# A change to a kernel

A Trainium2 kernel in raw Bass. Each change is traced through the code before it is run; then its result is given, and at the end why.

## The inputs

From the reference program:

~~~python
D_MODEL = 1024
BATCH = 1
SEQ = 512
DEPTH = 2
N_A_LAYERS = DEPTH // 2
N_B_LAYERS = DEPTH - N_A_LAYERS
PLE_DIM = 256
NORM_EPS = 1e-6
DN_HEADS = 8
DN_DK = 128
DN_DV = 128
DN_CONV = 4
DN_CHUNK = 64
DN_QK = DN_HEADS * DN_DK
DN_V = DN_HEADS * DN_DV
DN_IN = 2 * DN_QK + 2 * DN_V + 2 * DN_HEADS
DIL_CONFIGS = ((128, 1), (512, 4), (2048, 16))
N_ATT_GROUPS = len(DIL_CONFIGS)
HEAD_DIM = 128
Q_PER_GROUP = 4
KV_PER_GROUP = 2
Q_REP = Q_PER_GROUP // KV_PER_GROUP
ATT_BLOCK = 128
ALIBI_MAX = 8.0
Q_WIDTH = N_ATT_GROUPS * Q_PER_GROUP * HEAD_DIM
KV_WIDTH = N_ATT_GROUPS * 2 * KV_PER_GROUP * HEAD_DIM
ATT_OUT = Q_PER_GROUP * HEAD_DIM
MOE_GROUPS = 4
MOE_EXPERTS_PER_GROUP = 8
MOE_EXPERTS = MOE_GROUPS * MOE_EXPERTS_PER_GROUP
MOE_TOPK = 2
MOE_HIDDEN = 512
MOE_BLOCK = 128
kernel_name = 'yoco_deltanet_dilated_hmoe'
~~~

The reference program's inputs, by name, type and shape:

~~~text
x: float32 [1, 512, 1024]
p: float32 [2, 1, 512, 256]
a_norm: float32 [1, 1024]
a_w_in: float32 [1, 1024, 4112]
a_conv: float32 [1, 4, 3072]
a_A_log: float32 [1, 8]
a_dt_bias: float32 [1, 8]
a_o_norm: float32 [1, 128]
a_w_out: float32 [1, 1024, 1024]
kv_norm: float32 [1024]
w_kv: float32 [1024, 1536]
k_norm: float32 [3, 128]
b_norm: float32 [1, 1024]
b_w_q: float32 [1, 1024, 1536]
b_q_norm: float32 [1, 3, 128]
b_w_out: float32 [1, 512, 1024]
ffn_norm: float32 [2, 1024]
w_router_group: float32 [2, 1024, 4]
b_router_group: float32 [2, 4]
w_router_expert: float32 [2, 1024, 32]
b_router_expert: float32 [2, 32]
w1: float32 [2, 32, 1024, 512]
w3: float32 [2, 32, 1024, 512]
w2: float32 [2, 32, 512, 1024]
ple_norm: float32 [2, 1024]
w_ple_gate: float32 [2, 1024, 1024]
w_ple_proj: float32 [2, 256, 1024]
~~~

## The kernel

This version passes the check below. Parts that the changes do not touch are left out, as marked.

~~~python
from contextlib import ExitStack
import concourse.bass as bass
from concourse import mybir
import numpy as np
F32 = mybir.dt.float32
BF16 = mybir.dt.bfloat16
F32R = mybir.dt.float32r
I32 = mybir.dt.int32
ACT = mybir.ActivationFunctionType
ALU = mybir.AluOpType
AX = mybir.AxisListType
P = 128
D = 1024
SEQ = 512
NT = SEQ // P
DC = D // P
HALF = 512
EPS = 1e-6
PLE = 256
HEADS, DK = 8, 128
CONV = 4
QKV = 3 * HEADS * DK
GROUPS, QPG, KVPG, HD = 3, 4, 2, 128
# ... lines 24 to 33 left out
RING = 6
# ... lines 35 to 50 left out
class Ring:
    def __init__(self, buf, landed):
        self.buf, self.landed = buf, landed
        self.free, self.takes = [None] * RING, [0] * RING
    def load(self, sp, slot, dst, src):
        if self.free[slot]:
            sp.wait_ge(*self.free[slot])
        sp.dma_start(dst, src).then_inc(self.landed[slot], 16)
    def arrived(self, pe, slot, i=0):
        pe.wait_ge(self.landed[slot], (self.takes[slot] + 1 + i) * 16)
    def taken(self, slot, sem, value):
        self.takes[slot] += 1
        self.free[slot] = (sem, value)
    def flat(self, slot, n=4096):
        return self.buf[:, slot, 0:n]
# ... lines 66 to 77 left out
def slot_memory(k, slot):
    if slot < RING:
        return k.ring[:, slot, :]
    return k.ring2[:, slot - RING, :] if slot < RING + 2 else k.ring3[:, slot - RING - 2, :]
def pieces_in_slot(slot):
    return (PAIRS * PIECES - 1 - slot) // SLOTS_IN_RING + 1
def load_expert_pair(k, layer, pair, load):
    for m, w in enumerate((k.w1, k.w3, k.w2)):
        for half in range(2):
            load(2 * m + half, w[layer, half][bass.ds(pair, 1), :, :].rearrange("q p x -> (q p) x"))
def prefetch_experts(sp, k, layer, slots=range(RING)):
# ... lines 89 to 99 stand in the diff
        if piece == m:
            sp.dma_start(slot_memory(k, piece_slot(1, m)[0]), src).then_inc(k.landed_more[m], 16)
    sp.wait_ge(*dead)
    load_expert_pair(k, layer, 1, load)
def gate(k, layer, half):
    w = (k.ring3[:, 0, :], k.R.flat(GATE))[half].rearrange("p (c n) -> p c n", c=DC)
    return w, k.w_gate[layer].rearrange("(p c) n -> p c n", c=DC)[:, :, half * HALF:(half + 1) * HALF]
# ... lines 107 to 126 left out
def norm_scalar_rows(act, k, s, arrived=None, tiles=range(0, NT, 2)):
    for t in tiles:
        if arrived:
            act.wait_ge(*arrived[t])
# ... lines 131 to 145 left out
def norm_vector_rows(dve, k, s, arrived=None, tiles=range(1, NT, 2)):
    for t in tiles:
        if arrived:
            dve.wait_ge(*arrived[t])
# ... lines 150 to 153 left out
    dve.tensor_scalar(k.var[:, :], k.ss[:, :], 1.0 / D, EPS, ALU.mult, ALU.add).then_inc(s.var, 1)
# ... lines 155 to 164 left out
def variance(dve, k, s, by_scalar, by_vector):
    dve.wait_ge(s.ss_odd, by_vector)
    dve.wait_ge(s.ss, by_scalar)
    dve.tensor_scalar(k.var[:, :], k.ss[:, :], 1.0 / D, EPS, ALU.mult, ALU.add).then_inc(s.var, 1)
# ... lines 169 to 223 left out
def input_vector(dve, k, g):
    for a in range(NT // PAIR):
# ... lines 226 to 231 left out
        dve.tensor_scalar(k.var[:, t:t + PAIR], k.ss[:, t:t + PAIR], 1.0 / D, EPS, ALU.mult, ALU.add).then_inc(g.var, 1)
# ... lines 233 to 279 left out
def gates_pool(pool, k, g):
# ... lines 281 to 283 left out
    for j in range(1, PARTS):
        if j > 1:
            pool.wait_ge(g.folds, j - 1)
        pool.tensor_tensor(k.folded[:, :], first, k.ident[:, part_of(j)], ALU.add).then_inc(g.folds, 1)
# ... lines 288 to 347 left out
OUT_BANKS = (0, 1, 5, 6, 3, 4, 2, 7)
# ... lines 349 to 354 left out
def load_half_head(k, h, what):
    half = k.R.flat(what).rearrange("p (b x) -> p b x", b=2)[:, h % 2, :]
    return half, k.w_heads[h, what]
def delta_semaphores(k):
    s = Net()
# ... lines 360 to 372 stand in the diff
    return s
def invert_blocks(pool, k, s, g):
    part = slice(64 * g, 64 * (g + 1))
    L = k.Lb[part, :].rearrange("p (i j) -> p i j", i=BLOCK)
    T = k.Tb[part, :].rearrange("p (i j) -> p i j", i=BLOCK)
# ... lines 378 to 392 left out
def delta(k, loads, following):
    g = gate_semaphores(k)
    done, added = k.sem("dn_done"), k.sem("dn_added")
    s = delta_semaphores(k)
    R = k.R
    bank = k.bank
# ... lines 399 to 407 left out
    low, high = slice(0, P // 2), slice(P // 2, P)
    sides = ((slice(0, P), slice(0, P)), (low, high))
    with nc_block(k) as block:
        @block.tensor
        def _(pe):
            def queries_keys(h):
                pe.wait_ge(s.qk_landed[h % 2], 16 * (h // 2 + 1))
                w = load_half_head(k, h, 0)[0].rearrange("p (c j n) -> p c j n", c=DC, j=2)
                for j in range(2):
                    if h:
                        pe.wait_ge(s.conv, 2 * h - 1 + j)
                    for c in range(DC):
# ... lines 420 to 422 left out
                        if c == DC - 1:
                            m.then_inc(s.proj_qk, 1)
                        yield
            def values_gates(h):
                pe.wait_ge(s.vz_landed[h % 2], 16 * (h // 2 + 1))
                w = load_half_head(k, h, 1)[0].rearrange("p (c j n) -> p c j n", c=DC, j=2)
                for j in range(2):
# ... lines 430 to 433 left out
                    for c in range(DC):
                        m = pe.matmul(bank[j][:, :], w[:, c, j, :], k.xnT[:, c, :], start=(c == 0), stop=(c == DC - 1))
                        if c == DC - 1:
                            m.then_inc(s.proj_vz, 1)
# ... lines 438 to 446 stand in the diff
                pe.wait_ge(s.conv_v, HEADS)
                yield from unit(0, range(HEADS - 2))
                pe.wait_ge(s.sil_z, HEADS)
                yield from unit(1, range(HEADS - 2))
                pe.wait_ge(s.og, HEADS - 1)
                for u in range(2):
                    yield from unit(u, (HEADS - 2,))
                pe.wait_ge(s.Ts, HEADS)
                yield from unit(2, range(HEADS - 1))
                pe.wait_ge(s.nW, HEADS)
# ... lines 457 to 460 left out
            def keys(h, rest):
                q, kk = k.qk[:, h % 2, 0, :], k.qk[:, h % 2, 1, :]
                take(rest, DC)
                for j in range(2):
                    if h == 0 and j == 0:
                        pe.wait_ge(g.cb, 1)
                    pe.wait_ge(s.low, 2 * h + j + 1)
# ... lines 468 to 487 left out
            def squares_of(h):
                pe.wait_ge(s.olow, h + 1)
                wait(pe, s.ln_o, h)
                sum_of_squares(pe, k, bank[2], 0).then_inc(s.oss, 1)
            def recur(h, rest):
# ... lines 493 to 501 left out
                for l in range(JOINS):
# ... lines 503 to 511 left out
                    if l:
                        for t in range(NT):
                            last = pe.transpose(bank[5][low, t * P // 2:(t + 1) * P // 2], V[low, t, low], k.ident[low, low])
                        last.then_inc(s.Z, 1)
# ... lines 516 to 519 left out
                    if l:
                        pe.wait_ge(s.Ts, h + 1)
# ... lines 522 to 530 left out
                last.then_inc(s.W, 1)
                wait(pe, s.og, h)
                for t in range(NT):
                    last = pe.matmul(tile(bank[3], t), V[:, t, :], k.vb[:, t, :], start=True, stop=(t == 0),
                                     skip_group_check=True)
                    if t:
                        pe.wait_ge(s.nW, h + 1)
                        pe.wait_ge(s.St, 3 * h + t)
# ... lines 539 to 542 left out
                    pe.wait_ge(s.us, 4 * h + t + 1)
                    if t < NT - 1:
                        pe.matmul(tile(bank[4], t), k.kd[:, t, :], k.us[:, t, :], start=True,
                                  stop=True).then_inc(s.dS, 1)
# ... lines 547 to 569 left out
                recur(h, values_gates(h + 1))
            rest = early_units()
            recur(HEADS - 1, rest)
# ... lines 573 to 579 stand in the diff
            pe.wait_ge(s.og, HEADS)
            for u in range(2 * NT):
                for last in unit(u, (HEADS - 1,) if u <= EARLY else range(HEADS)):
                    pass
# ... lines 584 to 592 stand in the diff
                which, h = at
                tap = lambda n: k.conv_w[:, which, h * CONV + n:h * CONV + n + 1]
                dve.wait_ge(*arrived)
                dve.tensor_scalar(out, x[:, :], tap(CONV - 1), None, ALU.mult).then_inc(s.cstep, 1)
                for n in range(1, CONV):
                    dve.wait_ge(s.cstep, stepped + n)
                    ins = dve.scalar_tensor_tensor(out[:, n:], x[:, 0:SEQ - n], tap(CONV - 1 - n), out[:, n:],
                                                   ALU.mult, ALU.add)
# ... lines 601 to 609 left out
            def keys(h):
# ... lines 611 to 613 left out
                for j in range(2):
                    dve.wait_ge(s.sq, 2 * h + j + 1)
                    low_square(dve, k, k.sqr[:, j, :], j).then_inc(s.low, 1)
# ... lines 617 to 646 left out
            def low_output(h):
                dve.wait_ge(s.osq, h + 1)
                low_square(dve, k, k.osq[:, :], 0).then_inc(s.olow, 1)
            def tokens(h):
                wait(dve, s.X, JOINS * h)
                wait(dve, s.W, h)
                wait(dve, s.dS, 3 * h)
# ... lines 654 to 665 left out
            def outputs(h):
                dve.wait_ge(s.rn_o, h + 1)
                dve.scalar_tensor_tensor(k.og[:, :], bank[7][:, :], k.g_o[:, 0:1], k.rnorm[:, 2, :], ALU.mult,
                                         ALU.mult).then_inc(s.og_step, 1)
                dve.wait_ge(s.og_step, h + 1)
                dve.tensor_tensor(k.oT[:, h, :], k.og[:, :], k.vz[:, h % 2, 1, :], ALU.mult).then_inc(s.og, 1)
            def recur(h):
                T, V = k.T[:, h % 2, :, :], k.V[:, h % 2, :, :]
                for l in range(JOINS):
# ... lines 675 to 681 left out
                    else:
                        dve.wait_ge(s.Z, h + 1)
                        dve.tensor_copy(T[low, :, low], bank[5][low, 0:NT * P // 2].rearrange("p (t n) -> p t n", t=NT)).then_inc(
# ... lines 685 to 692 left out
                for t in range(NT - 1):
                    dve.wait_ge(s.dS, 3 * h + t + 1)
                    new, old = k.state[:, t % 2, :], k.state[:, (t - 1) % 2, :]
                    if t == 0:
                        dve.tensor_copy(new, tile(bank[4], 0)).then_inc(s.St, 1)
                    else:
                        dve.wait_ge(s.St, 3 * h + t)
                        dve.scalar_tensor_tensor(new, old, head_of(k.eGlast, h)[:, t:t + 1], tile(bank[4], t),
                                                 ALU.mult, ALU.add).then_inc(s.St, 1)
# ... lines 702 to 720 left out
            for u in range(2 * NT):
                dve.wait_ge(done, u + 1)
                out = k.H[:, u % NT, u // NT * HALF:(u // NT + 1) * HALF]
                dve.tensor_tensor(out, out, bank[OUT_BANKS[u]][:, :], ALU.add).then_inc(added, 1)
        @block.scalar
        def _(act):
# ... lines 727 to 737 left out
            def silu_vz(h):
                if h >= 2:
                    act.wait_ge(s.v_turned, h - 1)
                    act.wait_ge(s.og, h - 1)
                act.wait_ge(s.conv_v, h + 1)
                act.activation(k.vz[:, h % 2, 0, :], k.cv[:, 2, :], ACT.Silu).then_inc(s.sil_v, 1)
                act.wait_ge(s.proj_vz, 2 * h + 2)
                act.activation(k.vz[:, h % 2, 1, :], bank[1][:, :], ACT.Silu).then_inc(s.sil_z, 1)
# ... lines 746 to 764 left out
            def root(h):
                act.wait_ge(s.oss, h + 1)
                act.activation(k.rnorm[:, 2, :], bank[2][:, :], ACT.Ln, bias=k.eps[:, 0:1],
                               scale=1.0 / DK).then_inc(s.ln_o, 1)
                act.wait_ge(s.ln_o, h + 1)
                act.activation(k.rnorm[:, 2, :], k.rnorm[:, 2, :], ACT.Exp, scale=-0.5).then_inc(s.rn_o, 1)
            def recur(h):
                if h:
                    root(h - 1)
                act.wait_ge(s.W, h + 1)
                act.activation(k.nWT[:, :], bank[6][:, :], ACT.Copy, scale=-1.0).then_inc(s.nW, 1)
                for t in range(NT):
                    act.wait_ge(s.u, 4 * h + t + 1)
                    act.activation(k.us[:, t, :], tile(bank[3], t), ACT.Copy).then_inc(s.us, 1)
                act.wait_ge(s.o, h + 1)
                act.activation(k.sq_high[:, 0, :], bank[7][:, :], ACT.Square)
                act.activation(k.osq[:, :], bank[7][:, :], ACT.Square).then_inc(s.osq, 1)
# ... lines 782 to 794 left out
        def _(pool):
            gates_pool(pool, k, g)
            pool.memset(k.Tb[:, :], 0.0).then_inc(s.init, 1)
            pool.wait_ge(s.init, 1)
            pool.memset(k.Tb[:, 0:BLOCK * BLOCK:BLOCK + 1], 1.0).then_inc(s.init, 1)
# ... lines 800 to 802 left out
        def _(sp):
            per = P // BLOCK
            def weights(h, what):
                landed = (s.qk_landed, s.vz_landed)[what]
                if h >= 2:
                    sp.wait_ge((s.proj_qk, s.proj_vz)[what], 2 * (h - 1))
                dst, src = load_half_head(k, h, what)
                sp.dma_start(dst, src).then_inc(landed[h % 2], 16)
# ... lines 811 to 816 left out
            def gather(group):
                sp.wait_ge(s.exported, 16 * per * GROUP * (group + 1))
                sp.dma_start(k.Lb[64 * group:64 * (group + 1), :], k.L_blocks[group]).then_inc(s.blocks, 16)
            def scatter(group):
                sp.wait_ge(s.flipped, group + 1)
                for which, src in ((0, k.Tb), (1, k.Lb)):
                    for r in range(per):
# ... lines 824 to 827 left out
                        sp.dma_start(out, src[at:at + 16, :].rearrange("p (i j) -> p i j", i=BLOCK)).then_inc(s.returned, 16)
            def inverse(h):
                if h % GROUP == 0:
                    sp.wait_ge(s.returned, 16 * 2 * per * (h // GROUP + 1))
                if h >= 2:
                    sp.wait_ge(s.u, 4 * (h - 1))
# ... lines 834 to 843 stand in the diff
                for which in range(2):
                    sp.dma_start(k.inverses[which, h].rearrange("t i n -> i t n"),
                                 four(k.zeros[:, :])).then_inc(s.zeroed, 16)
            weights(2, 0)
            for h in range(HEADS - 1):
                export(h)
                if h + 3 < HEADS:
# ... lines 851 to 857 stand in the diff
            inverse(1)
            export(HEADS - 1)
            gather(1)
            for h in range(2, HEADS):
                weights(h, 1)
# ... lines 863 to 870 stand in the diff
    s = norm_semaphores(k, tag)
    (s.proj, s.sq, s.sums, s.ln, s.rn, s.out, s.scaled, s.vproj, s.v, s.xh, s.xh_odd, s.xq, s.low) = (
        k.sem(f"{tag}_{name}") for name in
        ("proj", "sq", "sums", "ln", "rn", "out", "scaled", "vproj", "v", "xh", "xh_odd", "xq", "low"))
    return s
def attend_semaphores(k):
    s = Net()
    (s.S, s.biased, s.peak, s.exp, s.inv, s.prob, s.turned, s.PTa, s.PTb, s.O, s.out, s.dist, s.w_out, s.done,
     s.added) = (
# ... lines 880 to 883 left out
def square(act, k, s, n, bank):
    act.wait_ge(s.proj, n + 1)
# ... lines 886 to 889 left out
def low_head(pool, k, s, n):
    pool.wait_ge(s.sq, n + 1)
    low_square(pool, k, k.sqr[:, n % 2, :], n % 2).then_inc(s.low, 1)
# ... lines 893 to 907 left out
        out, bank, rnorm = in_residues(out), residues(bank[:, :]), residues(rnorm)
    else:
        bank = bank[:, :]
    dve.scalar_tensor_tensor(out, bank, gain, rnorm, ALU.mult, ALU.mult).then_inc(s.out, 1)
class Keys:
    def __init__(self, k, s):
        self.k, self.s = k, s
        self.heads = GROUPS * KVPG
# ... lines 916 to 919 left out
    def tensor(self, pe):
        k, s, bank = self.k, self.s, self.k.bank
        def sums(j):
            pe.wait_ge(s.low, j + 1)
# ... lines 924 to 942 left out
        for j in range(KVPG):
            project(j, slice(AHEAD * P, SEQ)).then_inc(s.proj, 1)
        sums(0)
        for j in range(KVPG, self.heads):
# ... lines 947 to 950 left out
            project(j, slice(0, SEQ)).then_inc(s.proj, 1)
# ... lines 952 to 954 left out
        for n, (strided, d) in enumerate(self.units()):
# ... lines 956 to 967 left out
            last.then_inc(s.vproj, 1)
    def scalar(self, act):
        k, s, bank = self.k, self.s, self.k.bank
        act.activation(k.xn_last[:, HALF:], k.H[:, AHEAD, HALF:], ACT.Square, accum_out=k.ss[:, 0:1]).then_inc(s.ss, 1)
# ... lines 972 to 974 left out
        act.activation(k.xn_last[:, 0:HALF], k.H[:, AHEAD, 0:HALF], ACT.Copy, scale=k.rstd[:, AHEAD:NT]).then_inc(s.xn_odd, 1)
# ... lines 976 to 991 left out
    def vector(self, dve):
        k, s, bank = self.k, self.s, self.k.bank
        dve.wait_ge(s.ss, 1)
        dve.tensor_tensor(k.ss[:, AHEAD:NT], k.ss[:, AHEAD:NT], k.ss[:, 0:1], ALU.add).then_inc(s.ss_odd, 1)
        dve.wait_ge(s.ss_odd, 1)
        dve.tensor_scalar(k.var[:, AHEAD:NT], k.ss[:, AHEAD:NT], 1.0 / D, EPS, ALU.mult, ALU.add).then_inc(s.var, 1)
# ... lines 998 to 1000 left out
        dve.tensor_scalar(k.xn_last[:, HALF:], k.H[:, AHEAD, HALF:], k.rstd[:, AHEAD:NT], None, ALU.mult).then_inc(s.xn, 1)
        dve.wait_ge(s.turned, 1)
        low = bank[6][:, :].rearrange("p (c n) -> p c n", c=4)
        dve.tensor_tensor(k.xnT[:, 0:4, AHEAD * P:], low, bcast(k.g_kv[:, 0:4], 2, P), ALU.mult).then_inc(s.xnT, 1)
        dve.tensor_copy(k.xhT[:, 0:4, AHEAD * P:], low).then_inc(s.xh, 1)
# ... lines 1006 to 1008 left out
        for n, (strided, d) in enumerate(self.units()):
            dve.wait_ge(s.vproj, n + 1)
# ... lines 1011 to 1015 left out
def attention(k, preceding, load_out, following):
    kv, q, s = feature_semaphores(k, "kf"), feature_semaphores(k, "qf"), attend_semaphores(k)
    keys = Keys(k, kv)
    bank, R = k.bank, k.R
    blocks = [(qh, d) for qh in range(QPG) for d in range(4)]
# ... lines 1021 to 1027 stand in the diff
    def gain_of(n):
        return k.g_kq[:, 1, n % GROUPS:n % GROUPS + 1]
    def head_of_query(n):
        return n % GROUPS * QPG + n // GROUPS
    def place(u):
        return u // 2, u % 2
    with nc_block(k) as block:
        @block.tensor
        def _(pe):
            def sums(n):
                pe.wait_ge(q.low, n + 1)
                wait(pe, q.ln, n)
                sum_of_squares(pe, k, bank[SUMS], n % 2).then_inc(q.sums, 1)
            def project(n, chunks):
# ... lines 1042 to 1048 left out
                for c in chunks:
                    if n == 0:
                        pe.wait_ge(kv.xq, c + 1)
                    if n == 2 and c == 0:
                        pe.wait_ge(kv.v, 2 * NT)
                    last = pe.matmul(bank_of(n)[:, :], w[:, c, :], k.xhT[:, c, :], start=(c == 0), stop=(c == DC - 1))
                    if c == DC - 1:
                        last.then_inc(q.proj, 1)
                    if n and c == 3:
# ... lines 1058 to 1064 stand in the diff
                    if c == last:
                        ins.then_inc(s.done, 1)
            def scores(b):
                qh, d = blocks[b]
                head, tokens = qh // 2, slice(d * P, (d + 1) * P)
                pe.wait_ge(q.out, GROUPS * (qh + 1))
                wait(pe, s.biased, 2 * b)
                pe.matmul(bank[FULL][:, :], k.qT[:, qh, tokens], k.kT[:, head, :], start=True, stop=True)
                for g in (1, 2):
                    last = pe.matmul(bank[NEAR][:, (g - 1) * P:g * P], k.qT[:, g * QPG + qh, tokens],
# ... lines 1075 to 1082 left out
            def combine(b):
                qh, d = blocks[b]
                head = qh // 2
# ... lines 1086 to 1088 left out
                for n in range(6):
                    v = k.V[:, 0, n] if n < 4 else k.V[:, n - 3, d]
                    weights = k.PTa[:, n * P:(n + 1) * P] if n < 4 else k.PTb[:, (n - 4) * P:(n - 3) * P]
                    last = pe.matmul(bank[OUT][:, 0:P], v[:, head * HD:(head + 1) * HD], weights, start=(n == 0),
# ... lines 1093 to 1095 left out
            for g in range(GROUPS):
                R.takes[3 + g] += 1
            s.dist_landed = (R.landed[5], (R.takes[5] + 1) * 16)
            pe.wait_ge(kv.out, keys.heads)
# ... lines 1100 to 1113 stand in the diff
                        pe.wait_ge(s.out, HALVES)
                    if unit >= 2:
                        pe.wait_ge(s.added, unit - 1)
                    output(bank[unit % 2], unit, (0, 1), 0, 1)
                if b >= 0:
                    combine(b)
                if head < LAST:
                    project(head, range(DC // 2, DC))
                if b + 2 < NB:
                    scores(b + 2)
            pe.wait_ge(s.biased, 2 * NB)
            for u in range(3):
                output(bank[FINAL[u]], u, (2,), 2, 3)
# ... lines 1127 to 1139 stand in the diff
                scaled_head(dve, k, q, n, k.qT[:, head_of_query(n), :], bank_of(n), gain_of(n), True)
            def biased(b):
                qh, d = blocks[b]
# ... lines 1143 to 1146 left out
                dve.scalar_tensor_tensor(sc[:, 0:SEQ], k.dist[:, 3 - d:3 - d + SEQ], -slope(0, qh),
                                         bank[FULL][:, :], ALU.mult, ALU.add)
                for g in (1, 2):
# ... lines 1150 to 1152 left out
                    last.then_inc(s.biased, 1)
            def peak(b):
                dve.wait_ge(s.biased, 2 * b + 2)
# ... lines 1156 to 1161 left out
                dve.tensor_scalar(k.sc[:, b % 2, :], k.sc[:, b % 2, :], k.inv[:, b % 2:b % 2 + 1], None,
                                  ALU.mult).then_inc(s.prob, 1)
            def add(out_bank, u, times):
# ... lines 1165 to 1171 stand in the diff
            dve.tensor_scalar(k.g_kq[:, 1, :], k.g_kq[:, 1, :], HD ** -0.5, None, ALU.mult).then_inc(q.scaled, 1)
            dve.wait_ge(q.scaled, 1)
            for n in range(2):
                scaled(n)
            dve.wait_ge(*s.dist_landed)
            for b in range(-2, NB):
                if 0 <= b + 1 < NB:
                    biased(b + 1)
# ... lines 1180 to 1182 left out
                    dve.tensor_copy(k.PTb[:, :], bank[TURNED_NEAR][:, 0:2 * P]).then_inc(s.PTb, 1)
                if 0 <= b + 1 < NB:
                    peak(b + 1)
# ... lines 1186 to 1195 stand in the diff
                act.wait_ge(s.peak, b + 1)
                sc = k.sc[:, b % 2, :]
# ... lines 1198 to 1221 left out
        def _(pool):
            for n in range(keys.heads):
                low_head(pool, k, kv, n)
            for n in range(LAST):
                low_head(pool, k, q, n)
        @block.sync
# ... lines 1228 to 1234 stand in the diff
    (s.stored, s.tokens, s.logits, s.gdiff, s.gexp, s.ediff, s.eexp, s.chosen, s.ranks, s.most, s.steps, s.places,
     s.parts, s.extra, s.sums, s.cleared, s.both, s.even, s.odd, s.blank, s.p, s.product, s.kept) = (
# ... lines 1237 to 1300 left out
def route_vector(dve, k, s, layer):
# ... lines 1302 to 1346 left out
    dve.tensor_tensor(k.M[:, :, :], k.oh1[:, :, :], k.oh2[:, :, :], ALU.add).then_inc(s.chosen, 1)
# ... lines 1348 to 1352 left out
def route_pool(pool, k, s):
    pool.memset(k.by_expert[32:ODD, :], 0.0).then_inc(s.cleared, 1)
    pool.wait_ge(s.cleared, 1)
    pool.tensor_tensor(k.both[:, :], k.ident[:, 0:LOGITS], k.ident[:, ODD:ODD + LOGITS], ALU.add).then_inc(s.both, 1)
# ... lines 1357 to 1391 left out
     s.spread, s.added, s.fetching) = (
# ... lines 1393 to 1397 left out
def build_slots(dve, k, s, pair, i, alone=False):
# ... lines 1399 to 1403 left out
    dve.tensor_tensor(
        k.slot1h[:, :, :].rearrange("p t (e n) -> p t e n", e=2), bcast(ranks, 3, SLOTS),
        bcast(bcast(k.iota, 1, 2), 1, NT), ALU.is_equal).then_inc(s.slots, 1)
    dve.wait_ge(s.slots, i + 1)
    dve.tensor_scalar(ranks, ranks, float(SLOTS), None, ALU.subtract).then_inc(s.shift, 1)
def identify_tokens(pe, k, s, pair, i, alone=False):
    pe.wait_ge(s.slots, i + 1)
# ... lines 1411 to 1423 left out
def place_slots(dve, k, s, pair, i, alone=False):
    dve.wait_ge(s.ids, i + 1)
    held = k.held[:, bass.ds(pair, 1)]
    dve.tensor_reduce(held, k.bank[4][:, 0:2], AX.X, ALU.add).then_inc(s.held, 1)
# ... lines 1428 to 1430 left out
    dve.tensor_scalar(k.index[:, :], held, float(ABSENT), None, ALU.add).then_inc(s.index, 1)
# ... lines 1432 to 1437 left out
def fetch_rows(pool, k, s, layer, i, alone=False):
# ... lines 1439 to 1474 left out
def split_results(dve, k, s, i):
    for n in range(2):
        high, low = parts_of(k, n)
        dve.wait_ge(s.high, 2 * i + n + 1)
        dve.scalar_tensor_tensor(low, k.bank[2 + n][:, :], k.weight_now[:, 0:1], high, ALU.mult,
                                 ALU.subtract).then_inc(s.low, 1)
def add_results(dve, k, s, i, js):
    for j in js:
# ... lines 1483 to 1485 left out
        dve.tensor_tensor(out, out, k.bank[6 + j % 2][:, :], ALU.add).then_inc(s.added, 1)
def add_last(dve, k, s, i):
    for m in range(2 * NT):
# ... lines 1489 to 1491 left out
        dve.tensor_tensor(out, out, k.bank[m % 4][:, :], ALU.add).then_inc(s.added, 1)
def spread_last(pe, k, s, i):
    pe.wait_ge(s.Sb, i + 1)
    for m in range(2 * NT):
        t, n = m // 2, m % 2
        if m < 2:
            pe.wait_ge(s.low, 2 * i + n + 1)
        if m >= 4:
            pe.wait_ge(s.added, 8 * i + m - 3)
# ... lines 1501 to 1503 left out
def spread(pe, k, s, i, js, alone=False):
    for j in js:
        n, t = j // NT, j % NT
        if j == js[0]:
            pe.wait_ge(s.Sb, i + 1)
            pe.wait_ge(s.low, 2 * i + n + 1)
        if not alone or j >= 2:
            wait(pe, s.added, 8 * i + j - 1)
# ... lines 1512 to 1514 left out
def expert_up(pe, k, m, half, memory, out, done, arrived):
# ... lines 1516 to 1523 left out
    last.then_inc(done, 1)
# ... lines 1525 to 1529 left out
def expert_down(pe, k, s, i, memory, arrived, alone=False):
    pe.wait_ge(s.hT, i + 1)
    if not alone:
        wait(pe, s.low, 2 * i)
# ... lines 1534 to 1548 left out
    before = (lambda sem, value: None) if alone else (lambda sem, value: wait(act, sem, value))
# ... lines 1550 to 1563 left out
def experts_tensor(pe, k, s, r, layer):
    R = k.R
    landed = landed_counts(k, layer)
    def pair(j, q, first=False, last=False):
        i = TURN * j + q
        memory = lambda m: slot_memory(k, piece_slot(q, m)[0])
        def arrived(m):
            slot, time = piece_slot(q, m)
            sem, base = landed[slot]
            pe.wait_ge(sem, j * (16 * TURN * PIECES // SLOTS_IN_RING) + (base + 16 * (time + 1)))
# ... lines 1574 to 1618 left out
        R.free[slot] = ended(s, SLOTS_IN_RING * (pieces_in_slot(slot) - 1) + slot)
# ... lines 1620 to 1667 left out
def experts_loads(sp, k, s, r, layer):
    landed = [sem for sem, _ in landed_counts(k, layer)]
    def load_of(j, q, pieces=range(PIECES)):
        def load(m, src):
            if m not in pieces:
                return
            slot = piece_slot(q, m)[0]
            n = PIECES * q + m
            if j is not None and n >= SLOTS_IN_RING:
                sem, count = ended(s, n - SLOTS_IN_RING)
                sp.wait_ge(sem, j * (TURN * (2 if sem is s.yps else 1)) + count)
            elif j is not None:
                sem, count = ended(s, TURN * PIECES + n - SLOTS_IN_RING)
                sp.wait_ge(sem, (j - 1) * (TURN * (2 if sem is s.yps else 1)) + count)
            elif n >= SLOTS_IN_RING:
                sp.wait_ge(*ended(s, n - SLOTS_IN_RING))
            sp.dma_start(slot_memory(k, slot), src).then_inc(landed[slot], 16)
# ... lines 1685 to 1698 left out
def more_semaphores(k, layer):
    s = expert_semaphores(k, f"my{layer}")
    s.landed, s.done, s.reloaded = (k.sem(f"my{layer}_{name}") for name in ("landed", "done", "reloaded"))
    return s
def more_experts(eng, k, s, r, layer, body, first=None, then=None):
    eng.wait_ge(r.extra, 1)
    extra = eng.value_load(k.extra[0:1, layer:layer + 1], min_val=0, max_val=SEQ // SLOTS - 1)
    with eng.If(extra > 0):
        if first:
            first()
        with eng.Fori(0, extra) as p:
            with eng.Fori(0, PAIRS) as pair:
                i = p * PAIRS + pair
                eng.wait_ge(s.done, i + 1)
                body(i, pair)
        if then:
            eng.wait_ge(s.done, extra * PAIRS + 1)
            then()
def more_tensor(pe, k, s, i, pair):
# ... lines 1718 to 1721 left out
    pe.wait_ge(s.landed, (i + 1) * (16 * RING))
# ... lines 1723 to 1730 left out
    spread(pe, k, s, i, range(NT), alone=True)
    spread(pe, k, s, i, range(NT, 2 * NT), alone=True)
def more_vector(dve, k, s, layer, i, pair):
# ... lines 1734 to 1743 left out
    dve.wait_ge(s.added, 8 * i + 8)
    dve.sem_inc(s.done, 1)
# ... lines 1746 to 1766 left out
def ahead_scalar(act, k, s, a, j):
# ... lines 1768 to 1779 left out
    if j == 2 * AHEAD:
        act.wait_ge(s.sum, j + 1)
        act.activation(k.product[:, 0, :], k.H[:, AHEAD, 0:HALF], ACT.Square, accum_out=k.ss[:, AHEAD:NT]).then_inc(a.ss, 1)
# ... lines 1783 to 1787 left out
def ahead_vector(dve, k, s, a, j):
    if j == 2 * AHEAD - 1:
        dve.wait_ge(a.ss, AHEAD)
        dve.tensor_scalar(k.var[:, 0:AHEAD], k.ss[:, 0:AHEAD], 1.0 / D, EPS, ALU.mult, ALU.add).then_inc(a.var, 1)
# ... lines 1792 to 1803 left out
    R = k.R
# ... lines 1805 to 1841 left out
def embed_vector(dve, k, s, r, a, layer):
# ... lines 1843 to 1845 left out
    for j in range(2 * NT):
# ... lines 1847 to 1852 left out
        dve.tensor_tensor(out, out, k.sg[:, j % 2, :], ALU.add).then_inc(s.sum, 1)
        if a:
            ahead_vector(dve, k, s, a, j)
def feed_forward(k, layer, following):
# ... lines 1857 to 1864 left out
    with nc_block(k) as block:
        @block.tensor
        def _(pe):
# ... lines 1868 to 1873 left out
            pe.wait_ge(s.added, 8 * (PAIRS - 1))
# ... lines 1875 to 1881 left out
        def _(dve):
            route_vector(dve, k, r, layer)
            experts_vector(dve, k, s, r, layer)
            dve.wait_ge(s.added, 8 * PAIRS)
            dve.sem_inc(m.done, 1)
# ... lines 1887 to 1911 left out
        def _(sp):
            def more(slot, src):
# ... lines 1914 to 1920 stand in the diff
                sp.dma_start(dst, src).then_inc(e.p, 16)
            sp.wait_ge(*ended(s, PAIRS * PIECES - 8))
            sp.dma_start(*gate(k, layer, 0)).then_inc(e.gates, 16)
            sp.wait_ge(*ended(s, (PAIRS - 1) * PIECES + GATE))
            sp.dma_start(*gate(k, layer, 1)).then_inc(k.R.landed[GATE], 16)
            more_experts(sp, k, m, r, layer, lambda i, pair: load_expert_pair(k, layer, pair, more),
                         first=lambda: sp.wait_ge(*s.gate_landed),
                         then=lambda: sp.dma_start(*gate(k, layer, 1)).then_inc(m.reloaded, 16))
            if following:
# ... lines 1930 to 1937 left out
def host_distances():
    j = np.arange(P)
    dist = (4 * j[:, None] - np.arange(-3, SEQ)[None, :]).astype(np.float32)
# ... lines 1941 to 1968 left out
def build(nc, t, out):
    with ExitStack() as ctx:
# ... lines 1971 to 1973 left out
        def sb(name, shape, dt=F32):
            names.append(name)
            return scope[-1].enter_context(nc.sbuf_tensor(f"{name}_{len(names)}", shape, dt))
# ... lines 1977 to 1982 left out
        k.bank = [ctx.enter_context(nc.psum_tensor(f"bank{i}", [P, HALF], F32)) for i in range(8)]
# ... lines 1984 to 1988 left out
        k.ring2 = sb("ring2", [P, 2, 4096])
# ... lines 1990 to 2020 left out
        k.R = Ring(k.ring, [k.sem(f"landed{i}") for i in range(RING)])
# ... lines 2022 to 2033 left out
        with phase():
# ... lines 2035 to 2065 left out
            def loads(sp, g, weights):
# ... lines 2067 to 2072 left out
                for dst, src in early:
                    sp.dma_start(dst, src).then_inc(g.early, 16)
                weights(1, 0)
                for dst, src in late:
                    sp.dma_start(dst, src).then_inc(g.late, 16)
# ... lines 2078 to 2082 left out
            k.kt, k.L, k.A = (k.R.flat(slot).rearrange("p (h t n) -> p h t n", h=HEADS, t=NT) for slot in (2, 4, 5))
            k.qg = k.R.flat(3).rearrange("p (h n) -> p h n", h=HEADS)
            k.oT = k.ring2[:, 1, :].rearrange("p (h n) -> p h n", h=HEADS)
            k.vz = sb("vz", [P, 2, 2, SEQ])
            k.by_gate = k.vz[:, 0, 0, :]
            k.folded = sb("folded", [P, 2 * HEADS])
            k.sq_high, k.sq_low = (sb(name, [P, 2, SEQ], F32R) for name in ("sq_high", "sq_low"))
            k.rnorm = sb("rnorm", [P, 3, SEQ])
# ... lines 2091 to 2096 stand in the diff
            part = lambda at, n: by_head[:, at * SEQ:(at + n) * SEQ]
            four = lambda a: a.rearrange("p (t n) -> p t n", t=NT)
            k.qk = part(0, 4).rearrange("p (b j n) -> p b j n", b=2, j=2)
            k.sqr = part(4, 2).rearrange("p (j n) -> p j n", j=2)
            k.cv = by_head[:, 6 * SEQ:9 * SEQ].rearrange("p (j n) -> p j n", j=3)
            k.dif, k.glogB = (four(part(at, 1)) for at in (9, 10))
            k.eGrow = k.rnorm[:, 2, :]
            k.C = part(4, 2).rearrange("p (l t n) -> p l t n", l=JOINS, t=NT)
# ... lines 2105 to 2111 stand in the diff
                prefetch_experts(sp, k, 0, (0,))
            delta(k, loads, prefetch_first)
            end_phase()
        def group(w, slot, g):
            return (k.R.flat(slot).rearrange("p (c n) -> p c n", c=DC),
                    w.rearrange("(p c) n -> p c n", c=DC)[:, :, g * HALF:(g + 1) * HALF])
        def load_kv(sp):
            for g in range(GROUPS):
                k.R.load(sp, 3 + g, *group(t["w_kv"], 3 + g, g))
            for g in range(1, GROUPS):
                k.R.load(sp, g, *group(t["b_w_q"][0], g, g))
        def load_first_query(sp):
            sp.dma_start(*group(t["b_w_q"][0], 0, 0)).then_inc(k.R.landed[0], 16)
        for layer in range(2):
# ... lines 2126 to 2162 left out
            with phase():
                k.kT = k.ring3[:, 0, 0:3072].rearrange("p (h n) -> p h n", h=GROUPS * KVPG)
                k.V = k.ring3[:, 1, 0:3072].rearrange("p (g t n) -> p g t n", g=GROUPS, t=NT)
                k.qT = sb("qT", [P, GROUPS * QPG, SEQ])
                k.sqr = k.ring3[:, 0, 3072:].rearrange("p (j n) -> p j n", j=2)
                k.rnorm = k.ring3[:, 1, 3072:].rearrange("p (j n) -> p j n", j=2)
                k.PTb = sb("PTb", [P, 2 * P])
                k.sq_high, k.sq_low = (sb(name, [P, 2, SEQ], F32R) for name in ("sq_high", "sq_low"))
                (k.peak, k.total, k.inv) = (
# ... lines 2172 to 2187 stand in the diff
                attention(k, load_first_query, load_out, prefetch)
            end_phase()
_INS = ["x", "kv_norm", "w_kv", "b_norm", "b_w_q", "b_w_out", "a_norm", "a_A_log", "a_dt_bias", "a_o_norm",
        "a_w_out", "ffn_norm", "w1", "w3", "w2", "ple_norm", "w_ple_gate", "w_ple_proj"]
def kernel(**inputs):
# ... lines 2193 to 2203 left out
    heads = w_in[:, :4 * HEADS * DK].reshape(P, DC, 4, HEADS, DK)
# ... lines 2205 to 2226 left out
~~~

## The check

Each version is built for the chip and then run in the instruction-level simulator with its race detector on. The run must end, and the outputs must be finite and agree with the reference within bounds. A version can fail by a data race, a semaphore race, a deadlock, NaN or inf, wrong values, a read of memory that it has not written, or a refusal by the build. The simulator fills memory that was never written with NaN and refuses most reads of bytes that still belong to an earlier tile. The race detector takes semaphore waits and drains, with what follows from them, as order. Queue order serves between TensorE's matmuls and transposes, except in the row-tile case below; on another engine it does not order a compute instruction's write after an earlier compute instruction's read, whatever the distance. It also counts as data races, when nothing orders them, two engines on one PSUM bank and 32-partition quadrant, reads included; two matmuls from different row tiles of one tiling mode into one bank and quadrant; and two Pool instructions in which different Q7 cores both read or both write the same 16 partitions, the cores being counted from each operand's start partition. A wait on an engine's compute instruction covers its earlier compute instructions. Most reads of SBUF or PSUM bytes last written under another tensor's name are refused, padding included.

## Change 1, to the kernel above

~~~diff
--- before.py
+++ after.py
@@ -89,11 +89,6 @@
     def load(m, src):
         if m in slots:
             k.R.load(sp, m, slot_memory(k, m), src)
-    load_expert_pair(k, layer, 0, load)
-def load_at_start(sp, k, layer, m):
-    def load(piece, src):
-        if piece == m:
-            sp.dma_start(slot_memory(k, m), src).then_inc(k.R.landed[m], 16)
     load_expert_pair(k, layer, 0, load)
 def prefetch_second(sp, k, layer, m, dead):
     def load(piece, src):
@@ -360,13 +355,13 @@
     (s.proj_qk, s.proj_vz, s.conv, s.conv_v, s.cstep, s.sil, s.sil_v, s.sil_z, s.sq, s.ssq, s.grow, s.gB,
      s.clip, s.ln, s.rn, s.qkn, s.grams, s.turned, s.dec, s.eg, s.kt, s.L, s.A, s.qg, s.vstep, s.zeroed,
      s.exported, s.blocks, s.init, s.inv, s.flipped, s.returned, s.C, s.tok, s.v_turned, s.X, s.Xs, s.Y, s.Vs,
-     s.Z, s.Ts, s.W, s.nW, s.u, s.us, s.dS, s.St, s.o, s.osq, s.oss, s.ln_o, s.rn_o, s.og_step, s.og, s.low, s.olow) = (
+     s.Z, s.Ts, s.W, s.nW, s.u, s.us, s.dS, s.St, s.o, s.osq, s.oss, s.ln_o, s.rn_o, s.og_step, s.og, s.low, s.olow, s.w_late) = (
          k.sem(f"dn_{name}") for name in
             ("proj_qk", "proj_vz", "conv", "conv_v", "cstep", "sil", "sil_v", "sil_z", "sq", "ssq", "grow",
              "gB", "clip", "ln", "rn", "qkn", "grams", "turned", "dec", "eg", "kt", "L", "A", "qg", "vstep",
              "zeroed", "exported", "blocks", "init", "inv", "flipped", "returned", "C", "tok", "v_turned",
              "X", "Xs", "Y", "Vs", "Z", "Ts", "W", "nW", "u", "us", "dS", "St", "o", "osq", "oss", "ln_o",
-             "rn_o", "og_step", "og", "low", "olow"))
+             "rn_o", "og_step", "og", "low", "olow", "w_late"))
     s.qk_landed = [k.sem(f"dn_qk_landed{i}") for i in range(2)]
     s.vz_landed = [k.sem(f"dn_vz_landed{i}") for i in range(2)]
     s.inverse = [k.sem(f"dn_inverse{i}") for i in range(2)]
@@ -438,9 +433,9 @@
                         yield
             def unit(u, chunks):
                 n, t = u // NT, u % NT
-                w = R.flat(n).rearrange("p (h n) -> p h n", h=HEADS)
                 for c in chunks:
-                    yield pe.matmul(bank[OUT_BANKS[u]][:, :], k.oT[:, c, t * P:(t + 1) * P], w[:, c, :],
+                    w = k.w_out_late[c] if n else R.flat(0)[:, c * HALF:(c + 1) * HALF]
+                    yield pe.matmul(bank[OUT_BANKS[u]][:, :], k.oT[:, c, t * P:(t + 1) * P], w,
                                     start=(c == 0), stop=(c == HEADS - 1), skip_group_check=True)
             def early_units():
                 R.arrived(pe, 0)
@@ -573,7 +568,7 @@
             for _ in rest:
                 pass
             squares_of(HEADS - 1)
-            R.arrived(pe, 1)
+            pe.wait_ge(s.w_late, 16 * HEADS)
             pe.wait_ge(s.us, NT * HEADS)
             for _ in unit(4, range(HEADS - 1)):
                 pass
@@ -584,9 +579,8 @@
                 last.then_inc(done, 1)
             R.free[2], R.free[4] = (s.tok, 3 * HEADS), (s.C, JOINS * HEADS)
             R.free[3] = R.free[5] = (s.o, HEADS)
-            for n in range(2):
-                R.takes[n] += 1
-                R.free[n] = (done, NT * (n + 1))
+            R.takes[0] += 1
+            R.free[0], R.free[1] = (done, NT), (s.proj_vz, 2 * HEADS)
         @block.vector
         def _(dve):
             def conv(x, out, at, arrived, stepped, finished):
@@ -834,10 +828,13 @@
                 for which, dst in ((0, k.T), (1, k.V)):
                     sp.dma_start(dst[:, h % 2, :, :], k.inverses[which, h].rearrange("t i n -> i t n")).then_inc(
                         s.inverse[h % 2], 16)
-            def w_out(n):
-                sp.wait_ge(*((s.proj_qk, 2 * HEADS) if n == 0 else (s.proj_vz, 2 * HEADS)))
-                sp.dma_start(R.flat(n).rearrange("p (h n) -> p h n", h=HEADS),
-                             k.w_out[:, :, n * HALF:(n + 1) * HALF]).then_inc(R.landed[n], 16)
+            def w_out_first():
+                sp.wait_ge(s.proj_qk, 2 * HEADS)
+                sp.dma_start(R.flat(0).rearrange("p (h n) -> p h n", h=HEADS),
+                             k.w_out[:, :, 0:HALF]).then_inc(R.landed[0], 16)
+            def w_out_late(heads):
+                for h in heads:
+                    sp.dma_start(k.w_out_late[h], k.w_out[:, h, HALF:]).then_inc(s.w_late, 16)
             loads(sp, g, weights)
             sp.wait_ge(s.zeroed, 1)
             for h in range(HEADS):
@@ -851,7 +848,7 @@
                     weights(h + 3, 0)
                 if h == GROUP - 1:
                     gather(0)
-            w_out(0)
+            w_out_first()
             sp.wait_ge(s.zeroed, 1 + 16 * 2 * HEADS)
             scatter(0)
             inverse(0)
@@ -863,8 +860,8 @@
                 if h == GROUP:
                     scatter(1)
                 inverse(h)
-            w_out(1)
-            following(sp, (s.og, HEADS))
+            w_out_late(range(6))
+            following(sp, (s.og, HEADS), lambda: w_out_late(range(6, HEADS)), (s.og, HEADS - 1))
 NSCORE = SEQ + 2 * P
 NDIST = 3 + SEQ + 2 * P
 def feature_semaphores(k, tag):
@@ -1021,7 +1018,8 @@
     NB, LAST = len(blocks), GROUPS * QPG
     SUMS, FULL, NEAR, TURNED, TURNED_NEAR, OUT = 2, 3, 4, 5, 6, 7
     FINAL = (SUMS, FULL, NEAR, 0, 1, TURNED, TURNED_NEAR, OUT)
-    HALVES = NB // 2
+    HALVES, BEGUN = NB // 2, NB // 2 + 1
+    EARLY_UNITS = NB - BEGUN
     slope = lambda g, qh: 2.0 ** (-8.0 * (g * QPG + qh + 1) / (GROUPS * QPG))
     def bank_of(n):
         return bank[(0, 1, OUT)[n]] if n < 3 else bank[(n - 3) % 2]
@@ -1058,7 +1056,7 @@
                         sums(n - 1)
             def output(out, u, chunks, first, last):
                 t, n = place(u)
-                w = R.flat(3).rearrange("p (h n) -> p h n", h=QPG)
+                w = k.w_out_b
                 for c in chunks:
                     ins = pe.matmul(out[:, :], k.aoT[:, c, t * P:(t + 1) * P], w[:, c, n * HALF:(n + 1) * HALF],
                                     start=(c == first), stop=(c == last), skip_group_check=True)
@@ -1100,14 +1098,14 @@
             for n in range(3):
                 project(n, range(DC))
             for b in range(-2, NB):
-                head, unit = b + 5, b - HALVES
+                head, unit = b + 5, b - BEGUN
                 if b >= 0:
                     turn(b)
                 if head < LAST:
                     project(head, range(DC // 2))
                 elif head == LAST:
                     sums(LAST - 1)
-                else:
+                elif unit >= 0:
                     if unit == 0:
                         pe.wait_ge(s.w_out, 16)
                         pe.wait_ge(q.out, LAST)
@@ -1127,13 +1125,16 @@
             pe.wait_ge(s.out, NB)
             for u in range(2 * NT):
                 if u in (3, 4):
-                    pe.wait_ge(s.added, 2 * NT - 4 + u)
-                output(bank[FINAL[u]], u, (3,) if u < 3 else (2, 3), 2, 3)
+                    pe.wait_ge(s.added, EARLY_UNITS)
+                if u < EARLY_UNITS:
+                    output(bank[FINAL[u]], u, (3,) if u < 3 else (2, 3), 2, 3)
+                else:
+                    output(bank[FINAL[u]], u, range(QPG), 0, 3)
             for g in range(GROUPS):
                 R.takes[g] += 1
                 R.free[g] = (q.proj, LAST)
             R.takes[5] += 1
-            R.free[3], R.free[4], R.free[5] = (s.done, 4 * NT), (kv.vproj, 2 * NT), (s.biased, 2 * NB)
+            R.free[3], R.free[4], R.free[5] = (kv.vproj, 2 * NT), (kv.vproj, 2 * NT), (s.biased, 2 * NB)
         @block.vector
         def _(dve):
             def scaled(n):
@@ -1165,7 +1166,7 @@
                 t, n = place(u)
                 out = k.H[:, t, n * HALF:(n + 1) * HALF]
                 dve.wait_ge(s.done, times)
-                if times > 2 * NT:
+                if EARLY_UNITS < times <= 2 * EARLY_UNITS:
                     dve.wait_ge(s.added, u + 1)
                 dve.tensor_tensor(out, out, out_bank[:, :], ALU.add).then_inc(s.added, 1)
             keys.vector(dve)
@@ -1186,10 +1187,10 @@
                     normalise(b + 1)
                 if b + 4 < LAST:
                     scaled(b + 4)
-                if b >= HALVES:
-                    add(bank[(b - HALVES) % 2], b - HALVES, b - HALVES + 1)
+                if b >= BEGUN:
+                    add(bank[(b - BEGUN) % 2], b - BEGUN, b - BEGUN + 1)
             for u in range(2 * NT):
-                add(bank[FINAL[u]], u, 2 * NT + u + 1)
+                add(bank[FINAL[u]], u, EARLY_UNITS + u + 1)
         @block.scalar
         def _(act):
             def exps(b):
@@ -1228,7 +1229,7 @@
         def _(sp):
             preceding(sp)
             sp.wait_ge(kv.vproj, 2 * NT)
-            load_out(sp, s.w_out, R.landed[5])
+            load_out(sp, s.w_out, R.landed[5], (q.proj, LAST))
             following(sp, (s.biased, 2 * NB), (s.out, NB))
 def route_semaphores(k, layer):
     s = norm_semaphores(k, f"rt{layer}")
@@ -1914,7 +1915,6 @@
                 sp.dma_start(slot_memory(k, slot), src).then_inc(m.landed, 16)
             for dst, src in embedded(k, layer, 0):
                 sp.dma_start(dst, src).then_inc(r.p, 16)
-            load_at_start(sp, k, layer, 1 if layer == 0 else 3)
             experts_loads(sp, k, s, r, layer)
             sp.wait_ge(*ended(s, PAIRS * PIECES - 7))
             for dst, src in embedded(k, layer, 1):
@@ -2091,6 +2091,10 @@
             (k.T, k.V) = (shared[:, at:at + 1024].rearrange("p (b t n) -> p b t n", b=2, t=NT) for at in (5632, 6656))
             k.zeros = k.T[:, 0, :, :].rearrange("p t n -> p (t n)")
             (k.Lb, k.Tb) = (sb(name, [P, BLOCK * BLOCK]) for name in ("Lb", "Tb"))
+            spare = sb("spare", [P, 2 * HALF])
+            k.w_out_late = ([spare[:, n * HALF:(n + 1) * HALF] for n in range(2)]
+                            + [a[:, n * HALF:(n + 1) * HALF] for a in (k.Lb, k.Tb) for n in range(2)]
+                            + [k.vz[:, 0, n, :] for n in range(2)])
             k.step = shared[:, 7680:7680 + BLOCK * BLOCK // 4]
             k.state = shared[:, 7936:8192].rearrange("p (b n) -> p b n", b=2)
             by_head = shared[:, 0:11 * SEQ]
@@ -2105,7 +2109,10 @@
             k.kb, k.kd, k.vb, k.us = (four(part(at, 1)) for at in (9, 10, 1, 2))
             k.X = part(0, 1)[:, 0:NT * P // 2]
             k.nWT, k.osq, k.og = (part(at, 1) for at in (3, 6, 7))
-            def prefetch_first(sp, dead):
+            def prefetch_first(sp, dead, load_last, spent):
+                prefetch_experts(sp, k, 0, (1,))
+                sp.wait_ge(*spent)
+                load_last()
                 prefetch_experts(sp, k, 0, (2, 3, 4, 5))
                 for m in (2, 3):
                     prefetch_second(sp, k, 0, m, dead)
@@ -2172,16 +2179,18 @@
                     sb(name, [P, 2]) for name in
                     ("peak", "total", "inv"))
                 k.dist = k.R.flat(5, NDIST)
+                k.w_out_b = k.ring2[:, 1, :].rearrange("p (h n) -> p h n", h=QPG)
                 k.xn_last = k.ring3[:, 0, 3072:]
                 k.aoT = k.ring2[:, 0, 0:QPG * SEQ].rearrange("p (h n) -> p h n", h=QPG)
                 k.PTa = k.ring2[:, 0, 4096 - SEQ:]
                 k.sc = k.ring2[:, 0, QPG * SEQ:QPG * SEQ + 2 * NSCORE].rearrange("p (b n) -> p b n", b=2)
-                def load_out(sp, w_out, dist):
+                def load_out(sp, w_out, dist, projected):
                     sp.dma_start(k.dist, t["dist"]).then_inc(dist, 16)
-                    sp.dma_start(k.R.flat(3).rearrange("p (h n) -> p h n", h=QPG),
-                                 t["b_w_out"][0].rearrange("(h p) n -> p h n", p=P)).then_inc(w_out, 16)
+                    prefetch_experts(sp, k, 1, (3, 4))
+                    sp.wait_ge(*projected)
+                    sp.dma_start(k.w_out_b, t["b_w_out"][0].rearrange("(h p) n -> p h n", p=P)).then_inc(w_out, 16)
                 def prefetch(sp, no_keys, no_values):
-                    for slots in ((4,), (0, 1, 2), (5,)):
+                    for slots in ((0, 1, 2), (5,)):
                         prefetch_experts(sp, k, 1, slots)
                     prefetch_second(sp, k, 1, 2, no_keys)
                     prefetch_second(sp, k, 1, 3, no_values)
~~~

### Trace

1. Hunk list.
 - `load_at_start` goes.
 - Delta gains semaphore `s.w_late`.
 - `unit` takes its second-half weights from `k.w_out_late[c]`.
 - PE's `R.arrived(pe, 1)` becomes a wait on `s.w_late`; `R.takes[1]` is no longer raised and `R.free[1]` becomes `(s.proj_vz, 2 * HEADS)`.
 - SP gets `w_out_first` and `w_out_late(heads)`, and `following` takes two more arguments.
 - Attention: `BEGUN = 9`, `EARLY_UNITS = 7`; `output` reads `k.w_out_b`; final units, `added` and `done` counts and `R.free[3]` change; `load_out` takes `(q.proj, LAST)`.
 - `feed_forward` loses its `load_at_start`.
 - Build: new `spare` (4 KiB per partition), the `w_out_late` list, a new `prefetch_first`, `w_out_b` in `ring2[:, 1, :]`, and slots 3 and 4 prefetched in `load_out`.

2. Shapes of the late weights. `spare` is 1024 wide, giving pieces 0 and 1. `Lb` and `Tb` are `BLOCK * BLOCK` wide. `k.step` runs from 7680 for `BLOCK * BLOCK // 4` and `k.state` begins at 7936, so BLOCK is 32 and the width 1024: pieces 2 to 5. `k.vz[:, 0, n, :]` is SEQ = 512 wide: pieces 6 and 7. That makes eight pieces of [128, 512], and `k.w_out[:, h, HALF:]` has the same shape. All are SBUF, so they are legal as moving operands.

3. Are `Lb` and `Tb` dead when pieces 2 to 5 land? Each `scatter` issues 2 × 4 DMAs, 128 on `s.returned`; two groups make 256. `inverse(4)` waits `16 * 2 * per * (h // GROUP + 1)` = 16·2·4·2 = 256, before `w_out_late(range(6))` on the same SP queue. All scatter reads have therefore landed, and each scatter waited `s.flipped`. The printed users (Pool's two memsets of `k.Tb`, gather, `invert_blocks`, scatter) all lie before that. The full count of 256 is needed, so no partial DMA completion can satisfy it.

4. Is `vz[:, 0]` dead for pieces 6 and 7? Parity 0 belongs to heads 0, 2, 4, 6. `outputs(6)` reads `k.vz[:, h % 2, 1, :]` and increments `s.og` to 7. `load_last` runs after `sp.wait_ge(*spent)`, with spent = (s.og, 7). The v half is read by transposes that feed `vb`, the recurrence and so head 6's output; that chain precedes og = 7, though the lines holding its middle are left out. Head 7 uses parity 1. `by_gate` also sits there but belongs to the opening gates. The overwrite is ordered.

5. Does PE read only after landing? `pe.wait_ge(s.w_late, 16 * HEADS)` asks for 128, exactly eight DMAs, so sharing one semaphore is harmless. It precedes `unit(4, range(HEADS - 1))`, the first printed unit with n = 1. The early units shown are 0, 1 and 2, all n = 0; lines 457 to 460 are left out, but the old `R.arrived(pe, 1)` stood in the same place.

6. Could that wait deadlock? SP needs proj_vz = 16 for slot 1, then og = 7. proj_vz reaches 16 in `values_gates(7)`, taken during `recur(6)`. og = 7 belongs to head 6 and does not depend on the out-projection units behind the PE wait. `squares_of(HEADS - 1)` is issued before the PE wait, so head 7 can also finish. SP then reaches `load_last` before any wait on og = 8. There is no cycle.

7. Slot 1 bookkeeping. Nothing now increments `landed[1]` for w_out, and `R.takes[1]` is not raised; both vanish together. `prefetch_experts(sp, k, 0, (1,))` waits `(s.proj_vz, 16)`, after every read of the slot-1 head weights, and adds 16 to `landed[1]`, as the removed `load_at_start(…, 1)` did. For layer 1 the removed slot-3 load is replaced in `load_out`, one increment on `landed[3]` again. `landed_counts` is left out; apart from slot 1's w_out increment and take, which vanish together, the totals per slot are unchanged.

8. Attention slots 3 and 4. `prefetch_experts(sp, k, 1, (3, 4))` overwrites key and value weights. SP first waits `kv.vproj` at 2·NT = 8, the last value projection; PE issues key projections earlier, and matmuls complete in program order. Slot 3 no longer holds the out weights, since `output` reads `k.w_out_b`. So `R.free[3] = (kv.vproj, 8)` suffices.

9. `w_out_b` in `ring2[:, 1, :]`: who used these bytes? The definition of `k.xhT` is left out; the added wait on `(q.proj, LAST)` fits it lying there. `q.proj` = 12 follows the last `xhT` matmul, and `xnT` is dead by `vproj`. aoT, sc and PTa are all in `ring2[:, 0, …]`, so none of them collides. The [128, 4, 1024] view fills 4096 elements.

10. Does the q.proj wait stall PE? For b = 6, head = 11, so q.proj reaches 12. At b = 7 `sums(11)` runs; at b = 8, unit = -1, and nothing runs in that branch. At b = 9 PE waits `s.w_out` 16, which SP raises after q.proj = 12. The dist load goes before, so DVE's `dist_landed` does not depend on q.proj. Closed: the supply precedes the demand.

11. Early units: b = 9 to 15 give units 0 to 6 in banks 0, 1, 0, 1, 0, 1, 0. Unit 0 waits `s.out` 8, meaning the eight blocks of qh 0 and 1, the chunks read, and q.out 12, which frees the projection banks. Unit 2 waits added 1; unit 6 waits added 5, that of unit 4. DVE adds at the same b values, waiting done 1 to 7.

12. Final units. `FINAL` = 2, 3, 4, 0, 1, 5, 6, 7. Units 0 to 2 get chunk 2 with no `done` increment, as c never equals 3, then chunk 3. Units 3 to 6 get (2, 3) from start 2. Unit 7 has no early half, so it sums `range(QPG)` with start at 0 and stop at 3 in bank 7, after `s.out` 16. Each product is counted once.

13. Bank reuse at u = 3, 4: both wait added 7. Bank 0's last user is unit 6 (its add is number 7), bank 1's is unit 5 (number 6). Both are evacuated. `done` runs 7 + 8 = 15; DVE waits 7 + u + 1 = 8 to 15. For times 8 to 14 it waits added u + 1, its own early add of the same H slice; u = 7 at times 15 has no earlier add to follow. The condition's upper bound of 14 is exact.

14. Neighbouring calls: `prefetch_first` takes four arguments and gets four; `load_out` takes four and gets four; both semaphore tuples end in `w_late`. The total SBUF sum cannot be formed, because allocations are left out; growth is 4 KiB in one phase. The semaphore total is likewise hidden, growing by one.

15. Weighing: no printed line shows a missing order, a wrong count or a cycle. The riskiest new access is the DMA of pieces 6 and 7 into `vz[:, 0]`, closed by `sp.wait_ge(*spent)` with og = 7. Next is `w_out_b` over `ring2[:, 1]`, closed by `sp.wait_ge(*projected)`. The remaining doubt is space for `spare`. The forecast is a pass.

Verdict before the run: it passes the check (chance of passing: 86 in 100).

### Result

The version passed the check. It also gave the right result on a Trainium2 chip.

## Why change 1 passed

A near version failed with a data race:

~~~text
PsumBankConflict: PSUM bank conflict (core 0): PE WRITE(bank0) and the earlier DVE READ(bank0) both use PSUM bank 0, partitions 0-31, and nothing orders them: the earlier instruction is DVE instruction #942 and engine PE is only synchronized with DVE instructions through #941.
Prior Instruction I-7264 : DVE TensorTensor wait:S[at_done]>=7 out=[dt.float32@H_2_set+3072:[[4096, 128], [1, 512]]] in=[dt.float32@H_2_set+3072:[[4096, 128], [1, 512]], dt.float32@bank0_set:[[512, 128], [1, 512]]] op=AluOpType.add  update:S[at_added]++1
[cut]
~~~

From that version to this one:

~~~diff
--- before.py
+++ after.py
@@ -1126,5 +1126,5 @@
             for u in range(2 * NT):
                 if u in (3, 4):
-                    pe.wait_ge(s.added, EARLY_UNITS - 4 + u)
+                    pe.wait_ge(s.added, EARLY_UNITS)
                 if u < EARLY_UNITS:
                     output(bank[FINAL[u]], u, (3,) if u < 3 else (2, 3), 2, 3)
~~~

The easiest place to break is the reuse of banks 0 and 1 by the final out-projection units. With `BEGUN` = 9 and `EARLY_UNITS` = 7, early units 0 to 6 use `bank[unit % 2]`. Bank 0's last early unit is 6, whose add raises `s.added` to 7; bank 1's is unit 5, whose add raises it to 6. `FINAL` gives bank 0 to u = 3 and bank 1 to u = 4. `pe.wait_ge(s.added, EARLY_UNITS)` asks for 7 at both, so both banks have been read out.

The near version waited `EARLY_UNITS - 4 + u`: 6 at u = 3 and 7 at u = 4. Its message names a DVE add waiting for done 7 that reads bank 0 and updates H from element 3072, which is t = 3, n = 0: unit 6. PE was synchronised only through #941, one DVE instruction short of it. The wait of 6 at u = 3 reaches unit 5's add and no further; at b = 15 the copy into `k.PTb` stands between that add and unit 6's. The PE write is likely the first matmul of final u = 3.

The old `2 * NT - 4 + u` gave 7 and 8, right for eight early units, where unit 7 ended on bank 1. Seven units swap which bank is drained last.

The rule, two engines on one bank and quadrant, comes from the check and the message; the Trainium skill's PSUM page calls it a hardware error. The near version on a chip: not run.

The trace in hindsight. The forecast was right. Step 13 decided it: it set bank 0's last add at 7 and bank 1's at 6 against one wait of 7, exactly where the near version broke. The last step ranked the `vz` and `w_out_b` loads as riskier, yet the closing of the bank stands in step 13.



Among the steps resting on left-out lines: 4 (the middle of head 6's chain), 5 (early units past the printed ones), 7 (`landed_counts`), 8 (the order of key projections), 9 (the place of `xhT`) and 14 (space). The pass settles the space and semaphore totals for the build, and raises no fault from the others in the simulator; the reported chip run gave the right result.

To carry over. When a change makes the number of units alternating over two PSUM banks odd instead of even, recount which add drains each bank last and test every later wait on that count, since a formula that followed the old parity can fall one short.
